# A change to a kernel

A Trainium2 kernel in raw Bass. Each change is traced through the code before it is run; then its result is given, and at the end why.

## The inputs

From the reference program:

~~~python
D_MODEL = 1024
BATCH = 1
SEQ = 256
DEPTH = 2
N_MIXERS = 2
N_CONV_LAYERS = (DEPTH + 1) // 2
N_MLA_LAYERS = DEPTH // 2
N_DENSE_LAYERS = (DEPTH + 1) // 2
N_MOE_LAYERS = DEPTH // 2
CONV_WIDTH = 3
N_HEADS = 8
QK_NOPE_DIM = 128
QK_ROPE_DIM = 64
QK_HEAD_DIM = QK_NOPE_DIM + QK_ROPE_DIM
V_HEAD_DIM = 128
Q_LORA_RANK = 384
KV_LORA_RANK = 256
ROPE_THETA = 10000.0
Q_BLOCK = 128
D_FF_DENSE = 2816
N_EXPERTS = 8
TOP_K = 2
D_FF_EXPERT = 2048
EPS = 1e-6
DEPTH_2 = 1
CHUNK = 64
MEM_LEN = 256
FOX_HEADS = 8
FOX_HEAD_DIM = 64
FOX_WIDTH = FOX_HEADS * FOX_HEAD_DIM
POOL_WIDTH = D_MODEL - FOX_WIDTH
POOL_WINDOWS = (2, 4, 8, 16)
POOL_GROUPS = len(POOL_WINDOWS)
POOL_GROUP_DIM = POOL_WIDTH // POOL_GROUPS
IN_COLS = 3 * FOX_WIDTH + POOL_WIDTH + FOX_HEADS
MEM_HEADS = 4
MEM_HEAD_DIM = 128
MEM_WIDTH = MEM_HEADS * MEM_HEAD_DIM
D_FF = ((-(-8 * D_MODEL // 3) + 255) // 256) * 256
_drawn_inputs = setup_inputs
def setup_inputs(seed=0):
    out = dict(first_inputs(seed))
    for name, value in second_inputs(seed + 1).items():
        if name != "x":
            out[name + "_2"] = value
    return out
def setup_inputs(seed=0):
    import zlib
    import numpy as np
    out = dict(_drawn_inputs(seed))
    spreads = {}
    factors = {'mla_q_a_norm': 8.0,
     'mla_kv_a_norm': 6.504,
     'mla_q_norm': 8.0,
     'mla_k_norm': 7.701,
     'g_q_fox_2': 6.218,
     'g_k_fox_2': 8.0,
     'g_mem_q_2': 8.0,
     'g_mem_kv_2': 8.0,
     'g_q_mem_2': 8.0,
     'g_k_mem_2': 8.0,
     'g_ffn_2': 8.0}
    for name, (base, spread) in spreads.items():
        noise = np.random.default_rng([zlib.crc32(name.encode()), seed]).standard_normal(out[name].shape)
        drawn = base * np.exp(spread * noise) if base else spread * noise
        out[name] = __import__('jax').numpy.asarray(drawn.astype(out[name].dtype))
    for name, factor in factors.items():
        out[name] = (out[name] * factor).astype(out[name].dtype)
    return out
~~~

## The kernel

This version passes the check below. Parts that the changes do not touch are left out, as marked.

~~~python
from contextlib import ExitStack
import concourse.bass as bass
import numpy as np
from concourse import mybir
P = 128
F32 = mybir.dt.float32
F32R = mybir.dt.float32r
I32 = mybir.dt.int32
ALU = mybir.AluOpType
ACT = mybir.ActivationFunctionType
AX = mybir.AxisListType
D = 1024
KD = D // P
T = 2
S = T * P
# ... lines 16 to 32 left out
FOX_HEADS, FOX_DIM = 8, 64
FOX = FOX_HEADS * FOX_DIM
# ... lines 35 to 46 left out
C_END = C_SEL + FOX_HEADS * P
def shape_constants():
# ... lines 49 to 60 left out
    for h in range(FOX_HEADS):
# ... lines 62 to 123 left out
def build(nc, A, out, upto=None):
# ... lines 125 to 130 left out
    PARTS = ["conv", "ffn1", "mla", "moe", "fox", "mem", "ffn2"]
    parts = PARTS if upto is None else PARTS[:PARTS.index(upto) + 1]
    with ExitStack() as ctx:
        sems = {}
        def sem(name):
            if name not in sems:
                sems[name] = ctx.enter_context(nc.semaphore(name))
            return sems[name]
# ... lines 139 to 157 left out
        forget_w = sb("forget_w", [P, KD, FOX_HEADS])
        forget_hi = sb("forget_hi", [P, KD, FOX_HEADS], F32R)
        forget_lo = sb("forget_lo", [P, KD, FOX_HEADS], F32R)
        forget_b = sb("forget_b", [P, FOX_HEADS])
# ... lines 162 to 172 left out
        earlier = const[:, C_BEFORE:C_BEFORE + P]
# ... lines 174 to 205 left out
        region(mkv=[P, T, 2 * MEM], **memory,
               z=[P, T, 3 * FOX + HALF], fqT=[P, FOX_HEADS // 2, S], fkT=[P, FOX_HEADS // 2, S],
               mixed=[P, S], cs=[P, 6, T, FOX_HEADS], cT=[FOX_HEADS, S],
               f_ss=[P, T, 2 * FOX_HEADS], f_root=[P, T, 2 * FOX_HEADS], f_rinv=[P, T, 2 * FOX_HEADS],
# ... lines 210 to 218 left out
        bank = [ctx.enter_context(nc.psum_tensor(f"bank{i}", [P, HALF], F32)) for i in range(8)]
# ... lines 220 to 245 left out
        norm_parts = ["conv", "ffn1", "mla", "moe", "fox", "memkv", "mem", "ffn2"]
        per_norm, ffns = {p: 1 for p in norm_parts}, {"ffn1": 1, "ffn2": 1}
        heads = {"mla": HEADS, "fox": FOX_HEADS, "mem": MEM_HEADS}
# ... lines 249 to 268 left out
        ENDS2 = {"moe": 0, "fox": start_of["mem_q"], "mem": start_of["ffn2_up"]}.get(parts[-1], len(last))
# ... lines 270 to 272 left out
        GAIN_OF = {"conv": "norm_mix0", "ffn1": "norm_ffn0", "mla": "norm_mix1", "moe": "norm_ffn1", "fox": "g_mix_2",
# ... lines 274 to 312 left out
        def _(pool):
# ... lines 314 to 351 left out
            if "fox" in parts:
# ... lines 353 to 359 left out
        def _(act):
# ... lines 361 to 418 left out
            def attention(p, n_heads, blocks, scale, turn, value_part, filler=None):
                st, s_, p_, pT = M[p + "_st"], M[p + "_s"], M[p + "_p"], M[p + "_pT"]
                width = blocks[-1][1]
                def exps(h):
                    act.wait_ge(sem("scores_ready"), before(p, "scores_ready") + h + 1)
                    if h >= 2:
                        act.wait_ge(sem("pT_turned"), before(p, "pT_turned") + h - 1)
                    for t, (a, b) in enumerate(blocks):
                        ins = A_(p_[:, h % 2, a:b], s_[:, a:b], ACT.Exp, bias=st[:, h % 2, 1, t:t + 1],
                                 scale=scale, accum_out=st[:, h % 2, 2, t:t + 1])
                    ins.then_inc(sem("exps_done"), 1)
                def copy_turned(h):
                    act.wait_ge(sem("pT_turned"), before(p, "pT_turned") + h + 1)
                    if h >= 2:
                        act.wait_ge(sem("values_in_psum"), before(p, "values_in_psum") + h - 1)
                    A_(pT[:, h % 2, :], bank[7][:, :width], ACT.Copy).then_inc(sem("pT"), 1)
                def value_high(h):
                    act.wait_ge(sem("values_in_psum"), before(p, "values_in_psum") + h + 1)
                    dst, src = value_part(h, xT_hi)
                    A_(dst, src, ACT.Copy).then_inc(sem("value_high"), 1)
                def filled(h):
                    if filler:
                        filler(h)
                for i in range(-2, n_heads + 1):
                    for stage, h in ((turn, i + 2), (copy_turned, i), (value_high, i - 1), (filled, i), (exps, i + 1)):
                        if 0 <= h < n_heads:
                            stage(h)
# ... lines 446 to 490 left out
            if "mla" in parts:
# ... lines 492 to 565 left out
                attention("mla", HEADS, [(0, P), (P, 3 * P)], QK ** -0.5, turn,
# ... lines 567 to 620 left out
            if "fox" in parts:
# ... lines 622 to 624 left out
                norm("fox", x, x_ready["fox"], GAIN_OF["fox"], xT_hi, sumsq, root, lambda: w2.ahead(1 - AHEAD))
                act.wait_ge(sem("loaded_forget"), 32)
                A_(forget_hi[:, :, :], forget_w[:, :, :], ACT.Copy).then_inc(sem("forget_high"), 1)
                act.wait_ge(sem("rinv"), before("fox", "rinv") + 1)
# ... lines 629 to 648 left out
                for k in range(FOX_HEADS // 2):
# ... lines 650 to 657 left out
                def beside(h):
# ... lines 659 to 674 left out
                attention("fox", FOX_HEADS, [(0, P), (P, 3 * P)], FOX_DIM ** -0.5, lambda h: None, fox_value, beside)
# ... lines 676 to 689 left out
                act.wait_ge(sem("value_low"), before("fox", "value_low") + FOX_HEADS)
# ... lines 691 to 695 left out
            if "mem" in parts:
# ... lines 697 to 708 left out
                attention("mem", MEM_HEADS, [(0, S), (S, 2 * S)], MEM_DIM ** -0.5, lambda h: None,
# ... lines 710 to 714 left out
        def _(dve):
# ... lines 716 to 787 left out
            def attention(p, n_heads, blocks, scale, turn, add_bias, value_part, filler=None):
                st, s_, p_ = M[p + "_st"], M[p + "_s"], M[p + "_p"]
                def scores(h):
                    dve.wait_ge(sem("scores_in_psum"), before(p, "scores_in_psum") + h + 1)
                    if h:
                        dve.wait_ge(sem("exps_done"), before(p, "exps_done") + h)
                    add_bias(h, s_)
                    for t, (a, b) in enumerate(blocks):
                        ins = V.tensor_reduce(st[:, h % 2, 0, t:t + 1], s_[:, a:b], AX.X, ALU.max)
                    link(ins)
                    V.tensor_scalar(st[:, h % 2, 1, :], st[:, h % 2, 0, :], -scale, None, ALU.mult)\
                        .then_inc(sem("scores_ready"), 1)
                def probabilities(h):
                    dve.wait_ge(sem("exps_done"), before(p, "exps_done") + h + 1)
                    link(V.reciprocal(st[:, h % 2, 3, :], st[:, h % 2, 2, :]))
                    for t, (a, b) in enumerate(blocks):
                        ins = V.tensor_scalar(p_[:, h % 2, a:b], p_[:, h % 2, a:b], st[:, h % 2, 3, t:t + 1], None,
                                              ALU.mult)
                    ins.then_inc(sem("probs_ready"), 1)
                def value_low(h):
                    dve.wait_ge(sem("value_high"), before(p, "value_high") + h + 1)
                    lo_, src = value_part(h, xT_lo)
                    hi_, _ = value_part(h, xT_hi)
                    V.tensor_tensor(lo_, src, hi_.bitcast(F32), ALU.subtract).then_inc(sem("value_low"), 1)
                def filled(h):
                    if filler:
                        filler(h)
                for i in range(-2, n_heads + 1):
                    for stage, h in ((probabilities, i), (turn, i + 2), (scores, i + 1), (value_low, i - 1),
                                     (filled, i)):
                        if 0 <= h < n_heads:
                            stage(h)
# ... lines 820 to 884 left out
            if "mla" in parts:
# ... lines 886 to 971 left out
                attention("mla", HEADS, [(0, P), (P, 3 * P)], QK ** -0.5, turn, add_mask,
# ... lines 973 to 1120 left out
            if "fox" in parts:
                z, cs = M["z"], M["cs"]
                w2.ahead(-AHEAD)
                norm("fox", lambda: w2.ahead(1 - AHEAD))
# ... lines 1125 to 1131 left out
                V.tensor_copy(M["cT"][:, :], bank[7][:FOX_HEADS, :S]).then_inc(sem("forget_cT"), 1)
                w2.ahead(3)
                for t in range(T):
                    dve.wait_ge(sem("fox_head_squares"), t + 1)
                    V.tensor_reduce(M["f_ss"][:, t, :],
                                    M["fox_tmp"][:, t * 2 * FOX:(t + 1) * 2 * FOX].rearrange("p (h d) -> p h d", h=2 * FOX_HEADS),
                                    AX.X, ALU.add).then_inc(sem("fox_sums"), 1)
                dve.wait_ge(sem("forget_logits"), 1)
                for t in range(T):
                    ins = V.scalar_tensor_tensor(cs[:, 0, t, :], bank[7][:, S + t * FOX_HEADS:S + (t + 1) * FOX_HEADS],
# ... lines 1142 to 1146 left out
                for t in range(T):
                    zh = z[:, t, :2 * FOX].rearrange("p (h d) -> p h d", h=2 * FOX_HEADS)
# ... lines 1149 to 1153 left out
                def fox_group(j):
# ... lines 1155 to 1158 left out
                    ins.then_inc(sem("fox_vp_done"), 1)
                fox_group(2)
                dve.wait_ge(sem("forget_sum"), 1)
                summed = bank[7][:, :T * FOX_HEADS].rearrange("p (t h) -> p t h", t=T)
# ... lines 1163 to 1165 left out
                V.tensor_copy(M["cT"][:, :], bank[7][:FOX_HEADS, :S]).then_inc(sem("forget_cT"), 1)
                fox_group(3)
                def beside(h):
# ... lines 1169 to 1183 left out
                attention("fox", FOX_HEADS, [(0, P), (P, 3 * P)], FOX_DIM ** -0.5, lambda h: None, add_forget,
                          fox_value, beside)
# ... lines 1186 to 1202 left out
                residual("fox", w2, start_of["fox_out"] + 3)
            if "mem" in parts:
# ... lines 1205 to 1212 left out
                attention("mem", MEM_HEADS, [(0, S), (S, 2 * S)], MEM_DIM ** -0.5, lambda h: None, scale_scores,
# ... lines 1214 to 1218 left out
        def _(pe):
# ... lines 1220 to 1273 left out
            def out_beside(p, w):
                def beside(h):
# ... lines 1276 to 1279 left out
                return beside
# ... lines 1281 to 1327 left out
            def attention(p, n_heads, blocks, turn, score, value, filler=None):
                def probabilities(h):
                    pe.wait_ge(sem("probs_ready"), before(p, "probs_ready") + h + 1)
                    if h:
                        pe.wait_ge(sem("pT"), before(p, "pT") + h)
                    for at_, (a, b) in enumerate(blocks):
                        ins = turn_(bank[7][:, at_ * P:(at_ + 1) * P], M[p + "_p"][:, h % 2, a:b], ident)
                    ins.then_inc(sem("pT_turned"), 1)
                def scores(h):
                    if h:
                        pe.wait_ge(sem("scores_ready"), before(p, "scores_ready") + h)
                    score(h)
                def values(h):
                    pe.wait_ge(sem("pT"), before(p, "pT") + h + 1)
                    value(h)
                def filled(h):
                    if filler:
                        filler(h)
                for i in range(-2, n_heads + 1):
                    for stage, h in ((turn, i + 2), (scores, i + 1), (filled, i), (values, i - 1), (probabilities, i)):
                        if 0 <= h < n_heads:
                            stage(h)
# ... lines 1350 to 1388 left out
            if "mla" in parts:
# ... lines 1390 to 1442 left out
                def score(h):
# ... lines 1444 to 1451 left out
                def value(h):
# ... lines 1453 to 1461 left out
                CAUSAL = [(0, P), (P, 2 * P), (2 * P, 3 * P)]
                attention("mla", HEADS, CAUSAL, turn, score, value, out_beside("mla", W1))
# ... lines 1464 to 1541 left out
                        if c == 11:
                            turn_pick(JOB_PUT, e)
                        if c == 13:
                            turn_act(7, e, 2)
                    pe.wait_ge(sem("moe_pick"), 2 + e)
                    gather(8, e, 0)
                    gather(9, e, 1)
                    gates(JOB_GATE, e, e + 1)
                    for c in range(FE // 256):
                        if c == 1:
                            turn_act(11, e, 3)
                        if c == 0:
                            pe.wait_ge(sem("moe_drained"), PROLOGUE_JOBS + 8 + JOBS * e)
                        if c == 6:
                            pe.wait_ge(sem("moe_drained"), PROLOGUE_JOBS + 12 + JOBS * e)
                        wide(W1, MOE0 + 4 * EG + c, e, eth, etl, 2 * c, (4, 5), c == 0, c == FE // 256 - 1, tokens=1)
                pe.wait_ge(sem("moe_h"), T)
                pe.wait_ge(sem("moe_pick"), 1)
                gather(-4, 0, 0)
                gather(-3, 0, 1)
                gates(-2, 0, 0)
                turn_pick(-1, 0)
                with pe.Fori(0, E) as e:
                    expert(e)
                pe.wait_ge(sem("overflow_known"), 1)
                over = pe.value_load(overflow[0:1, 0:1], min_val=0, max_val=1)
                with pe.If(over > 0):
                    with pe.Fori(E, 2 * E) as e:
                        expert(e)
                pe.wait_ge(sem("moe_y"), 1 + E + over * E)
                pe.wait_ge(sem("moe_drained"), PROLOGUE_JOBS + E * JOBS + over * (E * JOBS))
                for n_, (t, half) in enumerate(((0, 0), (1, 0), (0, 1), (1, 1))):
                    scatter_into(bank[4 + n_], t, half).then_inc(sem("moe_last_scatter"), 1)
            if "fox" in parts:
                z, cs = M["z"], M["cs"]
                norm("fox", x, x_ready["fox"])
                free = [None, None, ("fox_qk_done", 1), ("fox_qk_done", 2)]
                def fox_group(j, between=None):
                    if free[j]:
                        pe.wait_ge(sem(free[j][0]), free[j][1])
                    group(W2, 2 * j, xT_hi, xT_lo, HALF, (2 * (j % 2), 2 * (j % 2) + 1), "fox" if j == 0 else None,
                          between)
                fox_group(0)
                norm("memkv", M["mem"], mem_ready)
                def forget_product():
                    pe.wait_ge(sem("xT_low"), before("memkv", "xT_low") + 4)
                    pe.wait_ge(sem("forget_low"), 1)
                    for k in range(KD):
                        ins = three(bank[7][:FOX_HEADS, :S], forget_hi[:, k, :], forget_lo[:, k, :], xT_hi[:, k, :],
                                    xT_lo[:, k, :], k == 0, k == KD - 1)
                    ins.then_inc(sem("forget_product"), 1)
                fox_group(1, forget_product)
                pe.wait_ge(sem("forget_cT"), 1)
                for t in range(T):
                    ins = turn_(bank[7][:, S + t * FOX_HEADS:S + (t + 1) * FOX_HEADS], M["cT"][:, t * P:(t + 1) * P],
                                ident[:FOX_HEADS, :FOX_HEADS])
                ins.then_inc(sem("forget_logits"), 1)
                fox_group(2)
                pe.wait_ge(sem("fox_heads_ready"), 2)
                for k in range(FOX_HEADS // 2):
                    if k >= 2:
                        pe.wait_ge(sem("fox_qkT"), k - 1)
                    for j in range(2):
                        for t in range(T):
                            c0 = j * FOX + k * P
                            ins = turn_(bank[4 + k % 2][:, (j * T + t) * P:(j * T + t + 1) * P], z[:, t, c0:c0 + P], ident)
                    ins.then_inc(sem("fox_pair_turned"), 1)
                pe.wait_ge(sem("forget_log"), 1)
                b = bank[7]
                ls = cs[:, 5, :, :]
                mm(b[:, 0:FOX_HEADS], upto_now, ls[:, 0, :], start=True, stop=True)
                mm(b[:, FOX_HEADS:2 * FOX_HEADS], ones, ls[:, 0, :], start=True, stop=False)
                mm(b[:, FOX_HEADS:2 * FOX_HEADS], upto_now, ls[:, 1, :], start=False, stop=True)\
                    .then_inc(sem("forget_sum"), 1)
                pe.wait_ge(sem("forget_sum_copied"), 1)
                for t in range(T):
                    ins = turn_(b[:FOX_HEADS, t * P:(t + 1) * P], cs[:, 0, t, :], ident)
                ins.then_inc(sem("forget_sum_turned"), 1)
                fox_group(3)
                pe.wait_ge(sem("forget_cT"), 2)
                def memory_product(quarter):
                    c, half, for_v = quarter // 2, quarter % 2, quarter // 4
                    wh, wl = weights(W2, start_of["mem_kv"] + c, 0)
                    if quarter == 4:
                        pe.wait_ge(sem("pool_low"), len(WINDOWS))
                    for k in (2 * half, 2 * half + 1):
                        row = 4 * (c % 2) + k
                        for t in range(T):
                            tok = slice(t * P, (t + 1) * P)
                            ins = three(bank[2 + 2 * for_v + t][:, :], M["memT_hi"][:, row, tok], M["memT_lo"][:, row, tok],
                                        wh[:, k * HALF:(k + 1) * HALF], wl[:, k * HALF:(k + 1) * HALF],
                                        row == 0, row == KD - 1)
                    if half:
                        ins.then_inc(W2.used, 1)
                def beside(h):
                    if h == 0:
                        pe.wait_ge(sem("fox_vp_done"), 2)
                        pe.wait_ge(sem("loaded_pool"), 32)
                        pe.wait_ge(sem("fox_qkT"), FOX_HEADS // 2)
                    if h < len(WINDOWS):
                        if h:
                            pe.wait_ge(sem("pool_mixed_copied"), h)
                        zp = z[:, :, 3 * FOX + h * P:3 * FOX + (h + 1) * P]
                        mm(bank[4][:, :S], zp[:, 0, :], M["bands"][:, h, 0, :], start=True, stop=False)
                        mm(bank[4][:, P:S], zp[:, 1, :], M["bands"][:, h, 1, P:], start=False, stop=True)\
                            .then_inc(sem("pool_mixed"), 1)
                    if 1 <= h <= len(WINDOWS):
                        pe.wait_ge(sem("pool_mixed_copied"), h)
                        if h > 1:
# ... lines 1651 to 1658 stand in the diff
                    qT, kT = M["fqT"][rows_, h // 2, :], M["fkT"][rows_, h // 2, :]
                    sel = const[:FOX_HEADS, C_SEL + h * P:C_SEL + (h + 1) * P]
                    for t, (a, keys) in enumerate(((0, P), (P, S))):
                        mm(bank[6][:, a:a + keys], qT[:, t * P:(t + 1) * P], kT[:, :keys], start=True, stop=False)
                        ins = mm(bank[6][:, a:a + keys], sel, M["cT"][:, :keys], start=False, stop=True)
                    ins.then_inc(sem("scores_in_psum"), 1)
                def value(h):
                    if h >= 4:
                        pe.wait_ge(sem("value_low"), before("fox", "value_low") + h - 3)
                    v = z[:, :, 2 * FOX + h * FOX_DIM:2 * FOX + (h + 1) * FOX_DIM]
                    o = bank[h // 2 % 2][FOX_DIM * (h % 2):FOX_DIM * (h % 2 + 1), :]
# ... lines 1670 to 1676 stand in the diff
                        for h in range(2):
                            for t in range(T):
                                ins = turn_(bank[4 + k][:, (h * T + t) * P:(h * T + t + 1) * P],
                                            src[:, t, (2 * k + h) * P:(2 * k + h + 1) * P], ident)
                        ins.then_inc(sem(name), 1)
                def before_out(c):
                    pe.wait_ge(sem("value_low"), before("fox", "value_low") + FOX_HEADS)
                    if c == 2:
                        pe.wait_ge(sem("mem_v_done"), 1)
                        pe.wait_ge(sem("mem_keys_ready"), 1)
                        turn_memory(M["mkv"], "mem_keys_turned")
                wide_all(W2, "fox_out", xT_hi, xT_lo, KD, before_out)
            if "mem" in parts:
                mkv, mq = M["mkv"], M["mq"]
                pe.wait_ge(sem("mem_kT"), MEM_HEADS // 2)
                norm("mem", x, x_ready["mem"])
                group(W2, start_of["mem_q"], xT_hi, xT_lo, HALF, (0, 1), "mem")
                pe.wait_ge(sem("mem_q_done"), 1)
                turn_memory(mq, "mem_queries_turned")
                def score_m(h):
                    pe.wait_ge(sem("mem_qT"), h // 2 + 1)
                    for t in range(T):
                        ins = mm(bank[6][:, t * S:(t + 1) * S], M["mqT"][:, h, t * P:(t + 1) * P], M["mkT"][:, h, :],
                                 start=True, stop=True)
                    ins.then_inc(sem("scores_in_psum"), 1)
                def value_m(h):
                    if h >= 2:
                        pe.wait_ge(sem("value_low"), before("mem", "value_low") + h - 1)
                    pT = M["mem_pT"][:, h % 2, :]
                    for m in range(T):
                        ins = mm(bank[VALUE_BANKS[h % 2]][:, :S], mkv[:, m, MEM + h * P:MEM + (h + 1) * P], pT[:, m * S:(m + 1) * S],
                                 start=(m == 0), stop=(m == T - 1))
                    ins.then_inc(sem("values_in_psum"), 1)
                attention("mem", MEM_HEADS, [(0, P), (S, S + P), (P, S), (S + P, 2 * S)], lambda h: None, score_m, value_m,
                          out_beside("mem", W2))
                out_rest("mem", W2, MEM // P // 2, MEM_HEADS)
            if "ffn2" in parts:
                ffn("ffn2", W2)
N_GAIN_LOADS = len(GAINS) - 1 + 2
def layout(inputs):
    const, bands = shape_constants()
    arrays = {n: np.ascontiguousarray(a) for n, a in inputs.items()}
    return arrays | {"shape_const": const, "shape_bands": bands}
def kernel(**inputs):
    import concourse.bacc as bacc
    from concourse.bass_utils import run_bass_kernel_spmd
    nc = bacc.Bacc("TRN2", target_bir_lowering=False, num_devices=1)
    arrays = {f"in_{n}": a for n, a in layout(inputs).items()}
    A = {n[3:]: nc.dram_tensor(n, a.shape, mybir.dt.from_np(a.dtype), kind="ExternalInput").ap()
         for n, a in arrays.items()}
    out = nc.dram_tensor("out_0", (1, S, D), F32, kind="ExternalOutput").ap()
    build(nc, A, out)
    return run_bass_kernel_spmd(nc, [arrays], core_ids=[0]).results[0]["out_0"]
~~~

## The check

Each version is built for the chip and then run in the instruction-level simulator with its race detector on. The run must end, and the outputs must be finite and agree with the reference within bounds. A version can fail by a data race, a semaphore race, a deadlock, NaN or inf, wrong values, a read of memory that it has not written, or a refusal by the build. The simulator fills memory that was never written with NaN and refuses most reads of bytes that still belong to an earlier tile. The race detector takes semaphore waits and drains, with what follows from them, as order. Queue order serves between TensorE's matmuls and transposes, except in the row-tile case below; on another engine it does not order a compute instruction's write after an earlier compute instruction's read, whatever the distance. It also counts as data races, when nothing orders them, two engines on one PSUM bank and 32-partition quadrant, reads included; two matmuls from different row tiles of one tiling mode into one bank and quadrant; and two Pool instructions in which different Q7 cores both read or both write the same 16 partitions, the cores being counted from each operand's start partition. A wait on an engine's compute instruction covers its earlier compute instructions. Most reads of SBUF or PSUM bytes last written under another tensor's name are refused, padding included.

## Change 1, to the kernel above

~~~diff
--- before.py
+++ after.py
@@ -1651,8 +1651,11 @@
                             pe.wait_ge(sem("pool_low"), h - 1)
                         mm(bank[5][:, :S], M["w_pool"][:, h - 1, :], M["mixed"][:, :], start=True, stop=True)\
                             .then_inc(sem("pool_mapped"), 1)
-                    if h != 4:
+                    if h not in (0, 4):
                         memory_product(h if h < 4 else h - 1)
+                def early_product(h):
+                    if h == 2:
+                        memory_product(0)
                 def score(h):
                     pe.wait_ge(sem("fox_qkT"), h // 2 + 1)
                     rows_ = slice(FOX_DIM * (h % 2), FOX_DIM * (h % 2 + 1))
@@ -1670,7 +1673,7 @@
                     pT = M["fox_pT"][:, h % 2, :]
                     mm(o[:, :S], v[:, 0, :], pT[:, :S], start=True, stop=False)
                     mm(o[:, P:S], v[:, 1, :], pT[:, S:], start=False, stop=True).then_inc(sem("values_in_psum"), 1)
-                attention("fox", FOX_HEADS, CAUSAL, lambda h: None, score, value, beside)
+                attention("fox", FOX_HEADS, CAUSAL, early_product, score, value, beside)
                 memory_product(7)
                 def turn_memory(src, name):
                     for k in range(MEM_HEADS // 2):
~~~

### Trace

1. Hunk 1: `if h != 4` becomes `if h not in (0, 4)`, so `beside(0)` no longer calls `memory_product(0)`. The new `early_product(h)` calls it when `h == 2`. It touches banks 2 and 3, W2 chunk `start_of["mem_kv"]`, and `memT_hi`/`memT_lo` rows 0 and 1. Hunk 2: the PE `attention("fox", ...)` takes `early_product` as its `turn` argument.

2. Calls by hand. The PE stages at trip i are turn(i+2), scores(i+1), filled(i), values(i-1), probabilities(i). At i=-2 turn(0) does nothing. At i=-1 turn(1) does nothing and scores(0) runs. At i=0 turn(2) runs quarter 0, followed by scores(1), then `beside(0)`. At i=1 `beside(1)` runs quarter 1. Later trips give quarters 2 and 3 at h=2 and 3, none at h=4, then 4, 5 and 6 at h=5, 6 and 7. Quarter 7 follows the attention. Every quarter still runs once and in order.

3. Are the accumulation flags intact? Quarter 0 has c=0, half=0, k=0 and 1, so rows are 0 and 1 and `row == 0` starts the group in each of banks 2 and 3. Quarter 1 carries on with rows 2 and 3. Between them come scores in bank 6, pool in banks 4 and 5, values in banks 0 and 1 and turns in bank 7. None starts a group in banks 2 or 3. This closes.

4. Does `W2.used` shift? `if half:` is false for quarter 0, so no increment moves. The chunk order is unchanged.

5. Who holds banks 2 and 3 before the moved write? `fox_group(3)` on PE writes `(2 * (3 % 2), 2 * (3 % 2) + 1)`, which is banks 2 and 3. DVE's `fox_group(3)` drains them and ends with `ins.then_inc(sem("fox_vp_done"), 1)`. DVE calls it for j=2 and then for j=3, so value 2 stands for the drain of banks 2 and 3.

6. Old waits before quarter 0: `beside(0)` had `pe.wait_ge(sem("fox_vp_done"), 2)`. Scores(1) before it had `pe.wait_ge(sem("scores_ready"), ... + 1)`, raised by DVE's scores(0), which follows DVE's `fox_group(3)`. Both now come after quarter 0 on the PE queue.

7. Do the waits that remain cover the drain? After PE's `fox_group(3)` stands `pe.wait_ge(sem("forget_cT"), 2)`. DVE issues the second `tensor_copy(M["cT"]...).then_inc(sem("forget_cT"), 1)` immediately before its `fox_group(3)`, so this wait covers work up to that copy and not the drain. Scores(0) waits `fox_qkT` at 1; those pairs were turned by PE before `fox_group(3)`, and ACT's pair loop stands before its attention. Nothing printed ties the first pair to the later drain.

8. Could the weight wait inside `weights(W2, start_of["mem_kv"], 0)` cover it? It would if DVE made that chunk's low part after the bank read. DVE's `w2.ahead` schedule inside `fox_group` is among lines left out. The fox groups use chunks 0 to 7, and `w2.ahead(3)` precedes DVE's group 2, so preparation runs ahead of use. A split made ahead of the drain gives no order for it. No printed split lies between the drain and the attention.

9. Could the same chunk wait hang instead? If the chunk were made only in DVE's `beside(0)`, DVE would first need scores(1), whose matmul is now behind quarter 0. The printed lookahead points to an earlier split, though the deciding lines are left out. A hang remains a secondary possibility.

10. Operands: rows 0 and 1 of `memT` come from the memkv norm. PE passed `xT_low` at `before("memkv", ...) + 4` in `forget_product`, and those bytes have no new writer in this span. The matmul form is unchanged and legal.

11. The collision in numbers: PE completes `fox_group(3)`, passes `forget_cT` 2 and scores(0), then starts writing `bank[2]` and `bank[3]` over all 128 partitions. DVE may still be reading both banks for z. The Trainium skill's PSUM page says a TensorE write beside a VectorE read of one bank and quadrant is a collision, even at different addresses, so a semaphore must order them. The two rows' first matmuls would also overwrite projection values before they are drained.

12. Weighing: the moved write has lost both printed orders against the drain, and only an unseen split placement could restore one. The forecast is a data race on banks 2 and 3 between PE's quarter 0 and DVE's third-group read. A hang through the chunk wait ranks behind it.

Verdict before the run: it fails with a data race (chance of passing: 20 in 100).

### Result

The version failed with a data race.

~~~text
PsumBankConflict: PSUM bank conflict (core 0): DVE READ(bank2) and the earlier PE WRITE(bank2) both use PSUM bank 2, partitions 0-31, and nothing orders them: the earlier instruction is PE instruction #4787 and engine DVE is only synchronized with PE instructions through #4774.
Prior Instruction I-7529 :  PE Matmult out=[dt.float32@bank2_set:[[512, 128], [1, 512]]] in=[dt.float32r@w_hi_set+512:[[8192, 128], [1, 512]], dt.float32r@memT_lo_set+256:[[2048, 128], [1, 128]]] start_tensor_calc=False stop_tensor_calc=False tile_size=(128, 128) tile_position=(0, 0) 
Current Instruction I-3661 : DVE TensorScalarPtr wait:S[w2_used]>=8 out=[dt.float32@z_set+1536:[[4096, 128], [1, 512]]] in=[dt.float32@bank2_set:[[512, 128], [1, 512]], dt.float32@rinv_set:[[2, 128], [1, 1]]] op0=AluOpType.mult reverse0=False op1=AluOpType.bypass reverse1=False apply_transpose=False is_tensor_scalar_addr=False is_scalar_tensor_tensor=False is_tensor_tensor_scan=False negate_second_output=False 
~~~

## Trying a fix

Steps 6, 7 and 11 found this: PE #4787 is quarter 0's matmul into bank 2, and DVE I-3661 is the group-3 drain into `z` at 1536; DVE knows PE only through #4774. A repair can put `fox_vp_done` at 2 before quarter 0, inside `early_product`.

~~~diff
--- before.py
+++ after.py
@@ -1656,4 +1656,5 @@
                 def early_product(h):
                     if h == 2:
+                        pe.wait_ge(sem("fox_vp_done"), 2)
                         memory_product(0)
                 def score(h):
~~~

The second `fox_vp_done` comes from the end of DVE's `fox_group(3)`, so both bank drains precede quarter 0. The new risk is a deadlock, but that DVE group precedes its attention and I-3661 waits only for `w2_used` at 8. The failed run also had quarter 0 past its chunk wait before this drain. A left-out wait in DVE's group or a second hidden reader remains possible, but both look unlikely. Chance of passing: 93 in 100.

The patched version passed the check.

The pass confirms that the race is gone and that the run ends; the patched version was not run on a chip. The patch cures the fault: it gives up only the overlap of quarter 0 with the drain, and the product stays ahead of scores(1). The older wait for the same count in `beside(0)` is now redundant but harmless. The forecast's remarks on left-out waits were guesses, marked as such. No other printed place needs mending.

## Why change 1 failed

The deciding rule is that two engines' accesses to one PSUM bank and quadrant must be ordered; here TensorE's write has to come behind VectorE's read of the old values. It comes from the check and from the PSUM page of the Trainium skill. Before the change, the wait in `beside(0)` and scores(1)'s wait on `scores_ready` both protected quarter 0. The result on a chip could be wrong too (not run): overlap is a collision, and if the write comes wholly before the drain, row 0's `start` matmul replaces projection values before they are read.

The trace in hindsight. The forecast was right, and steps 5 to 7 decided it. Step 11 has one false detail: "The two rows' first matmuls would also overwrite". Only row 0 starts a group, by `row == 0`, once per token tile in banks 2 and 3; row 1 accumulates. Step 3 also wrongly places values between quarters 0 and 1: at i=1 `values(0)` comes after `beside(1)`. Its conclusion about banks 2 and 3 stands.

Step 8 rested on left-out lines about where the weights are split; the message settles that the chunk wait gives no order here. Step 9's doubt about a hang rested on the same lines. The patched version keeps quarter 0 at the same place and ends, so no such hang occurs there.

To carry over. When a PE product moves earlier into PSUM banks that DVE drains, check that some order from the drain still stands ahead of it, by a wait on the drain's semaphore or on work that follows the drain. A wait that DVE raises just before the drain gives none.
